# A change to a kernel

A Trainium2 kernel in Tile. Each change is traced through the code before it is run; then its result is given, and at the end why.

## The inputs

From the reference program:

~~~python
D_MODEL = 1024
BATCH = 1
SEQ = 1024
DEPTH = 1
CHUNK = 64
EPS = 1e-6
N_BRANCH = 2
CONV_DIM = D_MODEL
CONV_WIDTH = 3
SSM_EXPAND = 2
D_SSM = SSM_EXPAND * D_MODEL
SSM_HEAD_DIM = 64
SSM_HEADS = D_SSM // SSM_HEAD_DIM
SSM_GROUPS = 8
SSM_STATE = 128
SSM_CONV_WIDTH = 4
SSM_CONV_DIM = D_SSM + 2 * SSM_GROUPS * SSM_STATE
DT_MIN = 1e-3
DT_MAX = 1e-1
D_FF = 4 * D_MODEL
N_MOD = 6
kernel_name = "hybrid_shortconv_ssd_gated_trunk"
_drawn_inputs = setup_inputs
def setup_inputs(seed: int = 0) -> dict:
    key = jax.random.key(seed)
    ks = jax.random.split(key, 24)
    d_proj = sum(proj_sizes())
    f32 = jnp.float32
    def nrm(k, shape, scale):
        return jax.random.normal(k, shape, f32) * scale
    dt0 = jnp.exp(jax.random.uniform(ks[10], (DEPTH, SSM_HEADS), f32,
                                     np.log(DT_MIN), np.log(DT_MAX)))
    dt_bias = dt0 + jnp.log(-jnp.expm1(-dt0))
    return {
        "x": nrm(ks[0], (BATCH, SEQ, D_MODEL), 1.0),
        "c": nrm(ks[1], (BATCH, D_MODEL), 1.0),
        "w_ada": nrm(ks[2], (DEPTH, D_MODEL, N_MOD * D_MODEL), 0.5 * D_MODEL ** -0.5),
        "b_ada": nrm(ks[3], (DEPTH, N_MOD * D_MODEL), 0.02),
        "ln1": 1.0 + nrm(ks[4], (DEPTH, D_MODEL), 0.1),
        "ln2": 1.0 + nrm(ks[5], (DEPTH, D_MODEL), 0.1),
        "w_in": nrm(ks[6], (DEPTH, D_MODEL, d_proj), D_MODEL ** -0.5),
        "conv_w": nrm(ks[7], (DEPTH, CONV_WIDTH, CONV_DIM), CONV_WIDTH ** -0.5),
        "ssm_conv_w": nrm(ks[8], (DEPTH, SSM_CONV_WIDTH, SSM_CONV_DIM), SSM_CONV_WIDTH ** -0.5),
        "ssm_conv_b": nrm(ks[9], (DEPTH, SSM_CONV_DIM), 0.01),
        "dt_bias": dt_bias,
        "a_log": jnp.log(jax.random.uniform(ks[11], (DEPTH, SSM_HEADS), f32, 1.0, 16.0)),
        "d_skip": 1.0 + nrm(ks[12], (DEPTH, SSM_HEADS), 0.1),
        "ssm_norm_w": 1.0 + nrm(ks[13], (DEPTH, D_SSM), 0.1),
        "w_conv_out": nrm(ks[14], (DEPTH, CONV_DIM, D_MODEL), CONV_DIM ** -0.5),
        "w_ssm_out": nrm(ks[15], (DEPTH, D_SSM, D_MODEL), D_SSM ** -0.5),
        "w_o": nrm(ks[16], (DEPTH, D_MODEL, D_MODEL), D_MODEL ** -0.5),
        "w_up": nrm(ks[17], (DEPTH, D_MODEL, D_FF), D_MODEL ** -0.5),
        "w_down": nrm(ks[18], (DEPTH, D_FF, D_MODEL), D_FF ** -0.5),
        "final_norm": 1.0 + nrm(ks[19], (D_MODEL,), 0.1),
    }
def setup_inputs(seed=0):
    import zlib
    import numpy as np
    out = dict(_drawn_inputs(seed))
    spreads = {}
    factors = {'ssm_conv_b': 8.0, 'd_skip': 7.332, 'ssm_norm_w': 3.407}
    for name, (base, spread) in spreads.items():
        noise = np.random.default_rng([zlib.crc32(name.encode()), seed]).standard_normal(out[name].shape)
        drawn = base * np.exp(spread * noise) if base else spread * noise
        out[name] = __import__('jax').numpy.asarray(drawn.astype(out[name].dtype))
    for name, factor in factors.items():
        out[name] = (out[name] * factor).astype(out[name].dtype)
    return out
~~~

## The kernel

This version passes the check below. Parts that the changes do not touch are left out, as marked.

~~~python
import contextlib
import concourse.bass as bass
import concourse.tile as tile
from concourse import mybir
from concourse.masks import make_identity, make_upper_triangular
F32 = mybir.dt.float32
F32R = mybir.dt.float32r
I32 = mybir.dt.int32
AF = mybir.ActivationFunctionType
ALU = mybir.AluOpType
PSUM = bass.MemoryType.PSUM
DRAM = bass.MemoryType.DRAM
P = 128
T = 1024
H = 512
KT = 8
NH = 32
NG = 8
NC_ = 8
EPS = 1e-6
RSQRT_SEED = 0x5F3759DF
NYE = 4
PARTS = ((0, 512, (1, 4, 6)), (512, 256, (1, 3, 4, 6)), (768, 256, (2, 5)))
LN1, LN2, FNORM = 0, 8, 16
CONVW = 24
SCW = CONVW + 24
SCB = SCW + 128
SNW = SCB + 32
BADA = SNW + 16
DSK = BADA + 48
NPAR = DSK + 16
def hybrid_trunk(tc, xT, par, hrows, crow, wada1, wada2, win, wdt, wco, wso, wo, wup, wdt_, wdn, out):
    nc = tc.nc
    pe, act, dve, pool, sp = nc.tensor, nc.scalar, nc.vector, nc.gpsimd, nc.sync
    def tt(o, a, b, op, eng=dve):
        return eng.tensor_tensor(out=o, in0=a, in1=b, op=op)
    def stt(o, a, s, b, op0, op1):
        return dve.scalar_tensor_tensor(out=o, in0=a, scalar=s, in1=b, op0=op0, op1=op1)
    def tsc(o, a, s1, s2, op0, op1, eng=dve):
        return eng.tensor_scalar(out=o, in0=a, scalar1=s1, scalar2=s2, op0=op0, op1=op1)
    hs = [slice(0, H), slice(H, T)]
    cp = tc.alloc_tile_pool(name="const", bufs=1)
    wp = tc.alloc_tile_pool(name="weights", bufs=4)
    dp = tc.alloc_tile_pool(name="scratch", bufs=1, space=DRAM)
    cp2 = tc.alloc_tile_pool(name="const2", bufs=1, side="right")
    mm = tc.alloc_tile_pool(name="mm", bufs=4, space=PSUM)
    prm = cp.tile([P, NPAR], F32, name="prm")
    ident = cp.tile([P, P], F32, name="ident")
    tri = cp.tile([P, P], F32, name="tri")
    ones = cp.tile([P, P], F32, name="ones")
    onec = cp.tile([P, P], F32R, name="onec")
    mcol = cp.tile([P, 48], F32, name="mcol")
    s1c = cp.tile([P, 8], F32, name="s1c")
    s2c = cp.tile([P, 8], F32, name="s2c")
    g1c = cp.tile([P, 8], F32, name="g1c")
    cp.tile([P, 24], F32, name="lpad")
    dcs = cp2.tile([P, 64], F32, name="dc")
    rp = tc.alloc_tile_pool(name="rpad", bufs=1, side="right")
    rp.tile([P, 24], F32, name="rpad")
    gl_d = dp.tile([16, P, T], F32, name="gl_d")
    y_d = dp.tile([16, P, T], F32, name="y_d")
    at_d = dp.tile([8, P, T], F32, name="at_d")
    s_d = dp.tile([8, P, T], F32, name="s_d")
    ac_d = dp.tile([NH, T], F32, name="ac_d")
    ssq_d = dp.tile([NG, T], F32, name="ssq_d")
    rst_d = dp.tile([NG, T], F32, name="rst_d")
    x1_d = dp.tile([8, P, T], F32, name="x1_d")
    hid_d = dp.tile([8, P, T], F32, name="hid_d")
    op_d = dp.tile([3, 4, P, 7, H], F32, name="op_d")
    z_d = dp.tile([16, P, T], F32, name="z_d")
    yc_d = dp.tile([8, P, T], F32, name="yc_d")
    def load_raw(src):
        raw = wp.tile([P, T], F32, name="wraw", bufs=3)
        sp.dma_start(raw, src)
        return raw
    def load_w(src, raw=None, eng=dve):
        if raw is None:
            raw = load_raw(src)
        hi = wp.tile([P, T], F32R, name="whi")
        act.copy(hi, raw)
        lo = wp.tile([P, T], F32R, name="wlo")
        tt(lo, raw, hi.bitcast(F32), ALU.subtract, eng=eng)
        return hi, lo
    def split(hi, lo, src):
        act.copy(hi, src)
        tt(lo, src, hi.bitcast(F32), ALU.subtract)
    def shift_split(hi, lo, src, col):
        act.activation(hi, src, AF.Identity, bias=col)
        return stt(lo, src, col, hi.bitcast(F32), ALU.add, ALU.subtract)
    last_mm = [None]
    def mm3(outs, wh, wl, xh, xl, start, stop):
        for o, h_, l_ in zip(outs, xh, xl):
            pe.matmul(o, lhsT=wh, rhs=h_, start=start, stop=False)
            pe.matmul(o, lhsT=wh, rhs=l_, start=False, stop=False)
        for o, h_ in zip(outs, xh):
            last_mm[0] = pe.matmul(o, lhsT=wl, rhs=h_, start=False, stop=stop)
    def proj(w, xh, xl, nk=KT, base=0, halves=(0, 1), width=H):
        wh, wl = w
        ps = [mm.tile([P, H], F32, name="mm")[:, :width] for _ in halves]
        for k in range(nk):
            c0 = base + k * P
            mm3(ps, wh[:, c0:c0 + P], wl[:, c0:c0 + P], [xh[k][h] for h in halves], [xl[k][h] for h in halves],
                k == 0, k == nk - 1)
        return ps
    def gtile(g):
        return 40 + 6 * g
    def tops_of(x4, c2, dc):
        t11, t12, t21, t22 = x4
        tt(t11, t12, t11, ALU.subtract)
        stt(t12, t22, dc, t12, ALU.add, ALU.subtract)
        stt(t22, t22, c2, t11, ALU.add, ALU.subtract)
        stt(t21, t21, c2, t22, ALU.add, ALU.subtract)
        return t11, t22, t12, t21
    def strassen_pair(tp_, w0, w1, X, evac, keep=True):
        a, b, c, d = [mm.tile([P, H], F32, name="mm") for _ in range(4)]
        r0, r1 = load_raw(w0), load_raw(w1)
        k1, k2 = hs
        def prod(o, w, i, x, first, last):
            for k in range(4):
                s_ = slice(i * H + k * P, i * H + k * P + P)
                for j, (l_, r_) in enumerate(((w[0], x[k][0]), (w[0], x[k][1]), (w[1], x[k][0]))):
                    last_mm[0] = pe.matmul(o, lhsT=l_[:, s_], rhs=r_, start=first and k == j == 0,
                                           stop=k == 3 and j == 2, skip_group_check=True)
        def wsplit(src, n=T):
            hi = wp.tile([P, T], F32R, name="whi")[:, :n]
            act.copy(hi, src)
            lo = wp.tile([P, T], F32R, name="wlo")[:, :n]
            tt(lo, src, hi.bitcast(F32), ALU.subtract)
            return hi, lo
        wa = wsplit(r0)
        s12 = tp_.tile([P, T], F32, name="s12", bufs=1)
        s34 = tp_.tile([P, T], F32, name="s34", bufs=1)
# ... lines 133 to 139 left out
        cu, cq = [tp_.tile([P, H], F32, name=n) for n in ("cu", "cq")]
# ... lines 141 to 152 left out
        cy = tp_.tile([P, H], F32, name="cy") if keep else cq
# ... lines 154 to 158 left out
    def rsqrt_eps(tp, src, scale, shape, tag):
        if shape[1] <= 8:
            n = shape[1]
            a = tp.tile([P, 32], F32, name=tag)
            m, r, t = a[:, 0:n], a[:, n:2 * n], a[:, 2 * n:3 * n]
        else:
            m, r, t = [tp.tile(shape, F32, name=tag + i) for i in "mrt"]
# ... lines 166 to 173 left out
    class Stats:
        def __init__(self, tp, pp, eng, nsum, tag=0, width=H):
            self.tp, self.pp, self.eng, self.nsum, self.tag, self.w = tp, pp, eng, nsum, tag, width
            self.n = 0
        def cols(self, sq, first, last):
            if first:
                self.st = self.pp.tile([P, H], F32, name="st")
            for j in range(self.w // P):
                pe.matmul(self.st[:, j:j + 1], lhsT=sq[:, j * P:j * P + P], rhs=ones[:, 0:1],
                          start=first and j == 0, stop=last, skip_group_check=True)
        def add(self, src):
            n, self.n = self.n, self.n + 1
            acc = self.nsum and n == 0
            s_ = self.tp.tile([P, H], F32, name="sacc" if acc else f"ssq{self.tag}", bufs=2)[:, :self.w]
# ... lines 188 to 196 left out
            if n == 7:
# ... lines 198 to 200 left out
                dg = self.tp.tile([P, 4, P], F32, name="sdg", bufs=1)[:, 0:nb, :]
                self.dg = tt(dg, ident.unsqueeze(1).broadcast_to([P, nb, P]), r.unsqueeze(2).broadcast_to([P, nb, P]), ALU.mult)
                self.rb = self.pp.tile([P, H], F32, name="st")[:, :self.w]
                pe.matmul(self.rb, lhsT=ones, rhs=dg.rearrange("p j t -> p (j t)"), start=True, stop=True)
    d0 = tc.alloc_tile_pool(name="dtc", bufs=1, side="right")
    dt_t = d0.tile([P, NC_, NH], F32, name="dt_t")
    de_t = d0.tile([P, NC_, NH], F32, name="de_t")
    acum = d0.tile([P, NC_, NH], F32, name="acum")
    edec = d0.tile([P, NC_, NH], F32, name="edec")
    hw = d0.tile([P, 128], F32, name="hw")
    hb = d0.tile([P, 64], F32, name="hb")[:, 0:32]
    z2 = d0.tile([P, NC_ * NH], F32, name="z2")
    up = tc.alloc_tile_pool(name="u", bufs=1, side="right")
    uh = [[up.tile([P, H], F32R, name=f"uh{k}{h}") for h in (0, 1)] for k in range(KT)]
    ul = [[up.tile([P, H], F32R, name=f"ul{k}{h}") for h in (0, 1)] for k in range(KT)]
    cbp = tc.alloc_tile_pool(name="cbp", bufs=1)
    glp = tc.alloc_tile_pool(name="glp", bufs=2)
    xk = {k: tc.alloc_tile_pool(name=f"xk{k}", bufs=1) for k in (3, 2, 1, 0)}
    p0x = tc.alloc_tile_pool(name="p0x", bufs=1)
    p0w = tc.alloc_tile_pool(name="p0w", bufs=4)
    p0 = tc.alloc_tile_pool(name="p0", bufs=2)
    ps0 = tc.alloc_tile_pool(name="ps0", bufs=2, space=PSUM)
    cb = cbp.tile([P, T], F32, name="cb")
    ct = glp.tile([P, T], F32, name="ct", tag="glt")
    dve.memset(ones, 1.0)
    dve.tensor_copy(onec, ones)
    make_identity(nc, ident)
    make_upper_triangular(nc, tri, val=1.0, diag=True)
    crw = glp.tile([1, T], F32, name="crw", tag="glt")
    block = nc.cur_bb.bb.instructions
    head = len(block)
    sp.dma_start(crw, crow)
    sp.dma_start(prm, par)
    rows_c = [mm.tile([P, H], F32, name="mm") for _ in (0, 1)]
    wps = mm.tile([P, H], F32, name="mm")
    def warm(n):
        for _ in range(n):
            pe.matmul(wps[:, 0:P], lhsT=ones, rhs=ones, start=True, stop=True)
    warm(3)
    for h in (0, 1):
        pe.matmul(rows_c[h], lhsT=ones[0:1, :], rhs=crw[:, hs[h]], start=True, stop=True)
    xt = [[xk[k % 4].tile([P, H], F32, name=f"x{k}{h}") for h in (0, 1)] for k in range(KT)]
    wa = {}
    def load_x(h):
        for k in range(KT):
            sp.dma_start(xt[k][h], xT[k, :, hs[h]])
    def load_ada(j):
        for q in (1, 0):
            wa[j, q] = p0.tile([P, T], F32, name="wada", bufs=4)
            sp.dma_start(wa[j, q], wada1[j, :, q])
    whs, wls, raws = [], [], []
    def load_f(f):
        raws.append(load_raw(win[f]))
        pl, nh, nl, n = (wp, "whi", "wlo", None) if f < 4 else (p0w, "whx", "wlx", None)
        whs.append(pl.tile([P, T], F32R, name=nh, bufs=n))
        wls.append(pl.tile([P, T], F32R, name=nl, bufs=n))
    def halves_of(f):
        act.copy(whs[f], raws[f])
        act.mul(wls[f], raws[f], -1.0)
        pool.dma_start(wls[f], win[f], accum_op=ALU.add)
    def gemv(w_, o):
        return dve.tensor_tensor_reduce(out=w_, in0=w_, in1=cb, scale=0.5, scalar=prm[:, BADA + o:BADA + o + 1],
                                        op0=ALU.mult, op1=ALU.add, accum_out=mcol[:, o:o + 1])
    load_x(0)
    load_ada(0)
    for f in range(3):
        load_f(f)
    load_ada(1)
    for f in range(3, 6):
        load_f(f)
    load_ada(2)
    accs = {}
    def square(h, k):
        sq = p0.tile([P, H], F32, name="ssq" if k else "sacc", bufs=2 if k else 1)
        act.activation(sq, xt[k][h], AF.Square)
        if k:
            tt(accs[h], accs[h], sq, ALU.add)
        else:
            accs[h] = sq
    st = ps0.tile([P, H], F32, name="st")
    def sums(h):
        for j in range(4):
            pe.matmul(st[:, 4 * h + j:4 * h + j + 1], lhsT=accs[h][:, j * P:j * P + P], rhs=ones[:, 0:1],
                      start=h == j == 0, stop=True, skip_group_check=True)
    def root(h):
        r = rsqrt_eps(p0, st[:, 4 * h:4 * h + 4], 1.0 / T, [P, 4], "nst")
        dg = p0.tile([P, 4, P], F32, name="sdg", tag="ssq", bufs=2)
        tt(dg, ident.unsqueeze(1).broadcast_to([P, 4, P]), r.unsqueeze(2).broadcast_to([P, 4, P]), ALU.mult)
        return dg
    def spread(dg):
        ps = ps0.tile([P, H], F32, name="st")
        pe.matmul(ps, lhsT=ones, rhs=dg.rearrange("p j t -> p (j t)"), start=True, stop=True)
        return ps
    def keep_rb(ps):
        rb = p0x.tile([P, H], F32, name=f"rb{len(rbs)}")
        act.copy(rb, ps)
        rbs.append(rb)
    def scale_col(j):
        gemv(wa[j, 1], 8 + j)
        stt(s1c[:, j:j + 1], mcol[:, 8 + j:9 + j], 1.0, prm[:, LN1 + j:LN1 + j + 1], ALU.add, ALU.mult)
    def scaled(j, h, rb=None):
        x_ = xt[j][h]
        stt(x_, x_, s1c[:, j:j + 1], rbs[h] if rb is None else rb, ALU.mult, ALU.mult)
    def shift_hi(j, h):
        act.activation(uh[j][h], xt[j][h], AF.Identity, bias=mcol[:, j:j + 1])
    def shift_lo(j, h):
        return stt(ul[j][h], xt[j][h], mcol[:, j:j + 1], uh[j][h].bitcast(F32), ALU.add, ALU.subtract)
    sps = {}
    def part(js, fs, h, kinds=(0, 1, 2)):
        for f in fs:
            if (f, h) not in sps:
                pl, nm = (mm, "mm") if (f < 4) == (h == 0) else (ps0, "sx" if f % 4 < 2 else "st")
                sps[f, h] = pl.tile([P, H], F32, name=nm)
        for j in js:
            for f in fs:
                for i in kinds:
                    w_, v_ = ((whs, uh), (whs, ul), (wls, uh))[i]
                    pe.matmul(sps[f, h], lhsT=w_[f][:, j * P:j * P + P], rhs=v_[j][h], start=j == i == 0,
                              stop=j == KT - 1 and i == 2, skip_group_check=True)
    def gl_half(f, h):
        t = glp.tile([P, T], F32, name="glt")
        for i in (0, 1):
            act.activation(t[:, hs[i]], sps[f + i, h], AF.Tanh, scale=0.5)
            act.dma_start(gl_d[f + i][:, hs[h]], t[:, hs[i]])
    rbs = []
    warm(9)
    for k in range(KT):
        square(0, k)
    for h in (0, 1):
        act.activation(ct[:, hs[h]], rows_c[h], AF.Tanh, scale=0.5)
        stt(cb[:, hs[h]], ct[:, hs[h]], 1.0, rows_c[h], ALU.add, ALU.mult)
    sums(0)
    warm(8)
    halves_of(0)
    dg = root(0)
    ps = spread(dg)
    halves_of(1)
    warm(10)
    scale_col(0)
    scaled(0, 0, ps)
    keep_rb(ps)
    gemv(wa[0, 0], 0)
    shift_hi(0, 0)
    halves_of(2)
    halves_of(3)
    for j in range(1, KT):
        scale_col(j)
        shift_lo(j - 1, 0)
        if j == 1:
            for i in (0, 1):
                part((0,), range(4), 0, (i,))
        scaled(j, 0)
        gemv(wa[j, 0], j)
        shift_hi(j, 0)
        if j == 1:
            load_ada(3)
            load_x(1)
            halves_of(4)
        if j == 2:
            load_ada(4)
            load_f(6)
            load_f(7)
            part((1,), range(4), 0, (0, 1))
            part((0, 1), range(4), 0, (2,))
            halves_of(5)
        if j == 3:
            load_ada(5)
            part((2,), range(4), 0)
            part((0, 1, 2), (4, 5), 0, (0, 1))
            square(1, 0)
            square(1, 1)
            halves_of(6)
        if j == 4:
            load_ada(6)
            part((3,), range(4), 0)
            part((3,), (4, 5), 0, (0, 1))
            part((0, 1, 2, 3), (4, 5), 0, (2,))
            for k in (2, 3, 4):
                square(1, k)
            halves_of(7)
            part((0, 1, 2, 3), (6,), 0, (0, 1))
        if j == 5:
            load_ada(7)
            part((4,), range(6), 0)
            part((4,), (6,), 0, (0, 1))
            for k in (5, 6, 7):
                square(1, k)
            part((0, 1, 2, 3, 4), (6,), 0, (2,))
            sums(1)
        if j == 6:
            part((5,), range(7), 0)
            dg = root(1)
        if j == 7:
            keep_rb(spread(dg))
            part((6,), range(7), 0)
            part(range(7), (7,), 0)
    shift_lo(7, 0)
    part((7,), range(8), 0)
    scaled(0, 1)
    for j in range(KT):
        shift_hi(j, 1)
        if j < KT - 1:
            scaled(j + 1, 1)
        rdy = shift_lo(j, 1)
        if j < 4:
            gl_half(2 * j, 0)
        part((j,), range(4, 8), 1)
    for f in (0, 2):
        for f_ in (f, f + 1):
            part(range(KT), (f_,), 1)
    last_of = {}
    pinned = {e_.engine for e_ in (pe, act, dve, sp)}
    for i_ in block[head:]:
        if i_.engine in pinned:
            if i_.engine in last_of:
                tc.add_manual_dep(i_, last_of[i_.engine].name, mybir.DependencyInfo(
# ... lines 417 to 420 left out
    p0.release()
    p0w.release()
    p0x.release()
    tks, X = [], {n: [] for n in ("11", "21", "22", "T1", "T2", "T3", "T4")}
    dc1 = dcs[:, 8:12]
    tt(dc1, mcol[:, 4:8], mcol[:, 0:4], ALU.subtract)
    for k in range(4):
        tks.append(tc.alloc_tile_pool(name=f"tk{k}", bufs=1, side="right", reuse_waits="tile"))
        with tc.issue_after(rdy.ins):
            ts4 = tops_of(xt[k] + xt[k + 4], mcol[:, 4 + k:5 + k], dc1[:, k:k + 1])
        for i, t in enumerate(ts4):
            o = [tks[-1].tile([P, H], F32R, name=f"t{i}{j}") for j in (0, 1)]
# ... lines 433 to 438 left out
    p0d = tc.alloc_tile_pool(name="p0d", bufs=1, reuse_waits="tile")
    wdr = p0d.tile([P, KT, NH], F32, name="wdr")
    sp.dma_start(wdr, wdt)
    wd = p0d.tile([P, KT, 2 * NH], F32R, name="wd")
    act.copy(wd[:, :, 0:NH], wdr)
    tt(wd[:, :, NH:2 * NH], wdr, wd[:, :, 0:NH].bitcast(F32), ALU.subtract)
    dtT = p0d.tile([2 * NH, T], F32, name="dtT", tag="dact")
    for h in (0, 1):
        ps = ps0.tile([P, H], F32, name="st")
# ... lines 448 to 451 left out
    sel = p0d.tile([2 * NH, NH], F32, name="sel")
    tt(sel, ident[:2 * NH, 0:NH], ident[:2 * NH, NH:2 * NH], ALU.add)
    ps = ps0.tile([P, H], F32, name="st")
# ... lines 455 to 460 left out
    pe1 = tc.alloc_tile_pool(name="pe1", bufs=2, reuse_waits="tile")
    gem = iter(range(32))
    def gemvs(n):
        for _, i in zip(range(n), gem):
            w_ = pe1.tile([P, T + 32], F32, name="wv", bufs=1)[:, 0:T]
            pool.dma_start(w_, wada2[i])
            gemv(w_, 16 + i)
    def as3(a):
        return a.rearrange("p (c h) -> p c h", c=NC_)
    def dt_chain():
        dc_ = pe1.tile([P, T + 32], F32, name="wv", bufs=1)
# ... lines 472 to 477 left out
        act.activation(ev, ev, AF.Exp, scale=-1.0)
# ... lines 479 to 493 left out
    for f in range(8, 16, 2):
        ts_ = [glp.tile([P, T], F32, name="glt") for _ in (0, 1)]
        def gl_ev(i, h, src):
            act.activation(ts_[i][:, hs[h]], src, AF.Tanh, scale=0.5)
# ... lines 498 to 504 left out
    for g in range(NG):
        ts_ = [glp.tile([P, T], F32, name="glt") for _ in (0, 1)]
        def z_ev(i, h, src):
            t = ts_[i][:, hs[h]]
            act.activation(t, src, AF.Tanh, scale=0.5)
            stt(t, t, 1.0, src, ALU.add, ALU.mult)
# ... lines 511 to 516 left out
    def taps(o, v, f):
        w0 = CONVW + 3 * f
        act.mul(o, v[:, 2:2 + T], prm[:, w0 + 2:w0 + 3])
        for j in (1, 0):
            stt(o, v[:, j:j + T], prm[:, w0 + j:w0 + j + 1], o, ALU.mult, ALU.add)
    for f0 in range(0, NYE, 2):
        ys_ = []
        for f in (f0, f0 + 1):
            y = glp.tile([P, T], F32, name="glt")
            v = pe1.tile([P, T + 32], F32, name="wv", bufs=1)
            pool.memset(v[:, 0:2], 0.0)
            keep = {}
            def v_ev(i, h, src):
                if (i, h) == (1, 1):
                    keep[0] = src
                elif (i, h) == (0, 0):
                    act.copy(y[:, hs[0]], src)
                else:
                    tt(v[:, 2 + H * h:2 + H * h + H], src, keep[0] if h else y[:, hs[0]], ALU.mult)
# ... lines 536 to 538 left out
        def y_ev(i, h, src):
            tt(ys_[i][:, hs[h]], src, ys_[i][:, hs[h]], ALU.mult)
# ... lines 541 to 544 left out
    for p_ in reversed(tks):
        p_.release()
    p0e = tc.alloc_tile_pool(name="p0e", bufs=1, reuse_waits="tile")
    ps1 = tc.alloc_tile_pool(name="ps1", bufs=2, space=PSUM)
    with tc.issue_after(last_mm[0].ins):
        strict = p0e.tile([P, P], F32, name="strict")
        tsc(strict, tri, -1.0, 1.0, ALU.mult, ALU.add)
        ps = ps1.tile([P, H], F32, name="st")
        pe.matmul(ps[:, :C2], lhsT=tri, rhs=z2, start=True, stop=True)
        act.copy(acum.rearrange("p c h -> p (c h)"), ps[:, :C2])
        ps = ps1.tile([P, H], F32, name="st")
        pe.matmul(ps[:, :C2], lhsT=strict, rhs=z2, start=True, stop=True)
        pe.matmul(ps[:, C2:2 * C2], lhsT=ones, rhs=z2, start=True, stop=True)
        v = p0e.tile([P, C2], F32, name="v")
# ... lines 559 to 561 left out
        acT = p0e.tile([NH, T], F32, name="acT", tag="dact")
        for h in (0, 1):
            ps = ps1.tile([P, H], F32, name="st")
# ... lines 565 to 572 left out
    p2g = [tc.alloc_tile_pool(name=f"p2g{i}", bufs=1, reuse_waits="tile") for i in (0, 1)]
    p2 = tc.alloc_tile_pool(name="p2", bufs=2, reuse_waits="tile")
    p2t = tc.alloc_tile_pool(name="p2t", bufs=2, reuse_waits="tile")
    pcf = tc.alloc_tile_pool(name="pcf", bufs=2, reuse_waits="tile")
    psA = tc.alloc_tile_pool(name="psA", bufs=2, space=PSUM)
    psB = tc.alloc_tile_pool(name="psB", bufs=1, space=PSUM)
    psC = tc.alloc_tile_pool(name="psC", bufs=1, space=PSUM)
    def xbc_tile(win_i, ci, dst):
        ps = proj(load_w(win[win_i]), uh, ul)
        raw = p2t.tile([P, T + 3], F32, name="raw")
# ... lines 583 to 585 left out
        a = p2t.tile([P, T], F32, name="cacc")
# ... lines 587 to 592 left out
    def proj_group(g):
        pg = p2g[g % 2]
        xs = pg.tile([P, 2, T], F32, name="xs")
        bf = pg.tile([P, T], F32, name="bf")
        cf = pg.tile([P, T], F32, name="cf")
        b = gtile(g)
        xbc_tile(b + 0, 2 * g, xs[:, 0, :])
        xbc_tile(b + 1, 2 * g + 1, xs[:, 1, :])
        xbc_tile(b + 2, 16 + g, bf)
        xbc_tile(b + 3, 24 + g, cf)
        return xs, bf, cf
    def ssd_group(g, xs, bf, cf, prev):
        state = None
        for c in range(NC_):
            cs = slice(c * P, c * P + P)
            acb = p2.tile([P, 4, P], F32, name="acb")
            sp.dma_start(acb, ac_d[4 * g:4 * g + 4, cs].partition_broadcast(P))
            A = psA.tile([P, 512], F32, name="A")
# ... lines 611 to 614 left out
            smk = p2.tile([P, P], F32, name="smk")
            tt(smk, A[:, 0:P], tri, ALU.mult)
            xd = p2.tile([P, 4, 64], F32, name="xd")
            xq = A[:, 128:384].rearrange("p (r k) -> p r k", r=4)
            tt(xd, xq, dt_t[:, c, 4 * g:4 * g + 4].unsqueeze(2).broadcast_to([P, 4, 64]), ALU.mult)
            if c < NC_ - 1:
                bt = p2.tile([P, P], F32, name="bt")
                act.copy(bt, A[:, 384:512])
                xe = p2.tile([P, 4, 64], F32, name="xe")
                tt(xe, xq, de_t[:, c, 4 * g:4 * g + 4].unsqueeze(2).broadcast_to([P, 4, 64]), ALU.mult)
            seg = p2.tile([P, 4, P], F32, name="seg")
# ... lines 626 to 630 left out
            Bk = psB.tile([P, 512], F32, name="B")
# ... lines 632 to 636 left out
            if c > 0:
# ... lines 638 to 641 left out
                ebc = p2.tile([P, 2, P], F32, name="ebc")
                for q in (0, 1):
                    act.activation(ebc[64 * q:64 * q + 64], acb[64 * q:64 * q + 64, q::2, :], AF.Exp)
                t1 = p2.tile([P, 2, P], F32, name="t1")
# ... lines 646 to 653 left out
            if c < NC_ - 1:
                C = psC.tile([P, H], F32, name="C")[:, 0:256]
                last = pe.matmul(C, lhsT=bt, rhs=xe.rearrange("p r k -> p (r k)"), start=True, stop=True)
                ns = p2.tile([P, 4, 64], F32, name="state")
# ... lines 658 to 666 left out
            if c == 5:
                zs = [p2.tile([P, T], F32, name="zs") for _ in (0, 1)]
# ... lines 669 to 677 left out
    def finish(prev, last):
# ... lines 679 to 682 left out
        for h in (0, 1):
            sqh, sql = [p2.tile([P, H], F32R, name=n, bufs=1) for n in ("sqh", "sql")]
            split(sqh, sql, zs[0][:, hs[h]])
            row = p2.tile([1, H], F32, name="row", bufs=1)
            ps = psC.tile([P, H], F32, name="C")
# ... lines 688 to 692 left out
    def rstd(i):
        sq = p2.tile([32, P], F32, name="sq", bufs=1)
        sp.dma_start(sq, ssq_d[4 * i:4 * i + 4].rearrange("g (c t) -> (g c) t", t=P))
        r = rsqrt_eps(p2, sq, 1.0 / 1024.0, [32, P], "y")
        tsc(r, r, 0.5, None, ALU.mult, ALU.bypass)
        act.dma_start(rst_d[4 * i:4 * i + 4].rearrange("g (c t) -> (g c) t", t=P), r)
    def conv_tile(f):
        ccs = pcf.tile([P, T], F32, name="ccs")
        v = pcf.tile([P, T + 2], F32, name="vv")
        pool.memset(v[:, 0:2], 0.0)
        cps = proj(load_w(win[16 + 3 * f]), uh, ul)
# ... lines 704 to 713 left out
    def drive(gen):
        try:
            next(gen)
            return None
        except StopIteration as e:
            return e.value
# ... lines 720 to 730 left out
    yy = tc.alloc_tile_pool(name="yy", bufs=8, side="right", reuse_waits="tile")
    yc = []
    for f in range(8):
        ccs = pcf.tile([P, T], F32, name="ccs")
        sp.dma_start(ccs, yc_d[f])
        y = yy.tile([P, 2, T], F32R, name="ys")
# ... lines 737 to 741 left out
    gp = tc.alloc_tile_pool(name="gp", bufs=3, side="right", reuse_waits="tile")
    gen = ssd_group(NG - 1, *cur, prev)
    prev = None
    for f in range(8):
        drive(gen)
        gt = gp.tile([P, T], F32, name="gt")
        sp.dma_start(gt, gl_d[f])
        ps = proj(load_w(wco[f]), ych, ycl)
# ... lines 750 to 753 left out
    p4 = tc.alloc_tile_pool(name="p4", bufs=2, side="right", reuse_waits="tile")
# ... lines 755 to 757 left out
    for b in range(4):
        yh, yl = [], []
        for k in range(4):
            kk = 4 * b + k
            if k % 2 == 0:
                rb_ = p4.tile([P, T], F32, name="rb", bufs=1)
                sp.dma_start(rb_, rst_d[kk // 2].partition_broadcast(P))
            yr = p4.tile([P, T], F32, name="yr")
            sp.dma_start(yr, y_d[kk])
            stt(yr, yr, prm[:, SNW + kk:SNW + kk + 1], rb_, ALU.mult, ALU.mult)
            ys = yy.tile([P, 2, T], F32R, name="ys")
# ... lines 769 to 771 left out
        if b == 1:
            for p_ in (psC, psB, psA, p2, p2g[1], p2g[0]):
                p_.release()
            sl = tc.alloc_tile_pool(name="slots", bufs=17, reuse_waits="tile")
            p5 = tc.alloc_tile_pool(name="p5", bufs=2, side="right", reuse_waits="tile")
        for f in range(8):
            if f % 2 == 0:
                w = load_w(wso[b, f // 2])
            if b == 0:
# ... lines 781 to 784 left out
                gt = gp.tile([P, T], F32, name="gt")
# ... lines 786 to 790 left out
            if b > 1:
                gt = gp.tile([P, T], F32, name="gt")
                sp.dma_start(gt, gl_d[8 + f])
            if b == 2:
                pc = p5.tile([P, T], F32, name="pc")
                sp.dma_start(pc, at_d[f])
            ps = proj(w, yh, yl, nk=4, base=(f % 2) * 512)
            for h in (0, 1):
                if b == 1:
                    at[f][h] = sl.tile([P, H], F32, name=f"s{h}")
# ... lines 801 to 807 left out
                if b == 3:
# ... lines 809 to 811 left out
                    mh[f][h] = sl.tile([P, H], F32R, name=f"s{h}")
                    ml[f][h] = sl.tile([P, H], F32R, name=f"s{h}")
# ... lines 814 to 819 left out
    xp = tc.alloc_tile_pool(name="x1", bufs=1, side="right", reuse_waits="tile")
    p6 = tc.alloc_tile_pool(name="p6", bufs=2, side="right", reuse_waits="tile")
    tp = tc.alloc_tile_pool(name="tops", bufs=1, reuse_waits="tile")
    pst = tc.alloc_tile_pool(name="pst", bufs=2, space=PSUM)
    x1 = [[None, None] for _ in range(8)]
    u2 = [[None, None] for _ in range(8)]
    for h in (0, 1):
        st = Stats(p6, pst, pool, 7)
        for f in range(8):
            x_ = xp.tile([P, H], F32, name=f"x{f}{h}")
# ... lines 830 to 835 left out
        for k in range(8):
            x_ = x1[k][h]
            stt(x_, x_, s2c[:, k:k + 1], st.rb, ALU.mult, ALU.mult)
            u2[k][h] = [sl.tile([P, H], F32R, name=f"s{h}") for _ in (0, 1)]
# ... lines 840 to 842 left out
    for h in (0, 1):
        for i in range(4):
            ps, = proj(ws[i], u2h, u2l, halves=(h,))
            r = p6.tile([P, H], F32, name="hid0", bufs=3)
            act.activation(r, ps, AF.Relu)
            act.activation(r, r, AF.Square)
            pool.dma_start(hid_d[i, :, hs[h]], r)
    X = {n: [] for n in ("11", "21", "22", "T1", "T2", "T3", "T4")}
    tt(dcs[:, 0:4], mcol[:, 28:32], mcol[:, 24:28], ALU.subtract)
    for k in range(4):
        for i, t in enumerate(tops_of(x1[k] + x1[k + 4], mcol[:, 28 + k:29 + k], dcs[:, k:k + 1])):
            o = [(sl.tile([P, H], F32R, name="s1") if i == 3 else tp.tile([P, H], F32R, name=f"t{i}{k}{j}")) for j in (0, 1)]
            split(*o, t)
            X[f"T{i + 1}"].append(o)
        X["11"].append(u2[k][0])
        X["21"].append(u2[k + 4][0])
        X["22"].append(u2[k + 4][1])
    p6.release()
    xp.release()
    ph = tc.alloc_tile_pool(name="hids", bufs=3, side="right", reuse_waits="tile")
    pe_ = tc.alloc_tile_pool(name="up", bufs=2, side="right", reuse_waits="tile")
    def stage(src):
        hr = ph.tile([P, 2, H], F32, name="hr")
        pool.dma_start(hr, src)
        return hr
    def stage_hid(i):
        return stage(hid_d[i].rearrange("p (h t) -> p h t", h=2))
    ups = [(8 * s + k, 8 * s + k + 4, s, k) for s in range(3) for k in range(4)] + [(28, 29, 3, 4), (30, 31, 3, 6)]
    for i0, i1, s, k in ups:
        hp = pe_.tile([P, 7, H], F32, name="hp")
        def up_evac(i, h, src):
            r = hp[:, 2 * i + h, :]
            act.activation(r, src, AF.Relu)
            act.activation(r, r, AF.Square)
        strassen_pair(pe_, wup[i0], wup[i1], X, up_evac, keep=False)
        if s == 3:
            for i in (0, 1):
                pool.dma_start(hid_d[k + i], hp[:, 2 * i:2 * i + 2, :].rearrange("p h t -> p (h t)"))
            continue
        x11, x12, x21, x22, t1, t2, t4 = [hp[:, i, :] for i in range(7)]
        tt(t1, x12, x11, ALU.subtract)
        tt(x12, x22, x12, ALU.subtract)
        tt(t2, x22, t1, ALU.subtract)
        tt(t4, x21, t2, ALU.subtract)
        st_ = pool.dma_start(op_d[s, k], hp)
        if (s, k) == (2, 2):
            with tc.issue_after(st_.ins):
                hrs = [stage_hid(i) for i in range(2)]
# ... lines 891 to 893 left out
    op = tc.alloc_tile_pool(name="ops", bufs=5, reuse_waits="tile")
    xp = tc.alloc_tile_pool(name="x2", bufs=1, reuse_waits="tile")
    ds = tc.alloc_tile_pool(name="ds", bufs=4, side="right", reuse_waits="tile")
    x1 = [[xp.tile([P, H], F32, name=f"y{f}{h}") for h in (0, 1)] for f in range(8)]
    cus = [xp.tile([P, H], F32, name=f"c{p}") for p in range(4)]
    def operand(srcs):
        t = op.tile([P, 2, 4, H], F32R, name="op")
        for q, s_ in enumerate(srcs):
            split(t[:, 0, 2 * q:2 * q + 2, :], t[:, 1, 2 * q:2 * q + 2, :], s_())
        return t
    def hid_block(b):
        hh, hl = [], []
        for j in (0, 1):
            t = operand([lambda i=4 * b + 2 * j + q: hrs.pop(0) if hrs else stage_hid(i) for q in (0, 1)])
            for q in (0, 1):
                hh.append([t[:, 0, 2 * q + h, :] for h in (0, 1)])
                hl.append([t[:, 1, 2 * q + h, :] for h in (0, 1)])
        return hh, hl
    def gate(f, h, src):
        stt(x1[f][h], src, mcol[:, 40 + f:41 + f], x1[f][h], ALU.mult, ALU.add)
    hh, hl = hid_block(0)
    for f in range(8):
        if f % 2 == 0:
            w = load_w(wdn[0, f // 2])
        for h in (0, 1):
            sp.dma_start(x1[f][h], x1_d[f, :, hs[h]])
        ps = proj(w, hh, hl, nk=4, base=(f % 2) * 512)
        for h in (0, 1):
            gate(f, h, ps[h])
    def raw_of(s, parts):
        r = ds.tile([P, 2, H], F32, name="dr")
        for i, (f, k) in enumerate(parts):
            sp.dma_start(r[:, i, :], wdt_[s, f, :, hs[k]])
        return [r[:, i, :] for i in range(len(parts))]
    for s in range(3):
        bank, s12 = [None] * 4, [None] * 4
        def piece(n, p):
            f0, f1 = 2 * p, 2 * p + 1
            if n < 2:
                return raw_of(s, [(f0, n)])[0], wdt_[s, f0, :, hs[n]]
            if n == 6:
                return raw_of(s, [(f1, 1)])[0], wdt_[s, f1, :, hs[1]]
            if n == 2:
                a21, a22 = raw_of(s, [(f1, 0), (f1, 1)])
                a11, = raw_of(s, [(f0, 0)])
                s12[p] = ds.tile([P, 2, H], F32, name="s12")
# ... lines 940 to 944 left out
            v = ds.tile([P, H], F32, name="s34", bufs=3)
# ... lines 946 to 952 left out
        for n, blk in enumerate((0, 2, 5, 4, 3, 1, 6)):
            t = operand([lambda q=q: stage(op_d[s, 2 * q:2 * q + 2, :, blk, :].rearrange("k p t -> p k t")) for q in (0, 1)])
            first = n in (0, 2, 3, 5)
            for q in (0, 1):
                wh = wp.tile([P, T], F32R, name="whi")
                wl = wp.tile([P, T], F32R, name="wlo")
# ... lines 959 to 966 left out
                for i in (0, 1):
                    p = 2 * q + i
                    if first:
                        bank[p] = mm.tile([P, H], F32, name="mm")
                    o = bank[p]
                    for k in range(4):
                        c_ = slice(i * H + k * P, i * H + k * P + P)
                        for j, (l_, r_) in enumerate(((wh, 0), (wh, 1), (wl, 0))):
                            pe.matmul(o, lhsT=l_[:, c_], rhs=t[:, r_, k, :], start=first and k == j == 0,
                                      stop=k == 3 and j == 2, skip_group_check=True)
                    if n == 0 and s == 0:
                        act.copy(cus[p], o)
                    elif n in (0, 2):
                        tt(cus[p], o, cus[p], ALU.add)
                    else:
                        gate(2 * p + (n in (3, 5, 6)), int(n in (3, 4, 5)), o)
    for p in range(4):
# ... lines 984 to 986 left out
    p7 = tc.alloc_tile_pool(name="p7", bufs=2, side="right", reuse_waits="tile")
    hh, hl = hid_block(1)
    ws = [load_w(wdn[1, i]) for i in range(4)]
    for t0, tw, onpool in PARTS:
        h, o = t0 // H, t0 % H
        win_ = slice(o, o + tw)
        st = Stats(p7, pst, pool, 6, width=tw)
        xs_ = [x1[f][h][:, win_] for f in range(8)]
        for f in range(8):
            ps, = proj(ws[f // 2], [[v[h][:, win_]] for v in hh], [[v[h][:, win_]] for v in hl],
                       nk=4, base=(f % 2) * 512, halves=(0,), width=tw)
            stt(xs_[f], ps, mcol[:, 40 + f:41 + f], xs_[f], ALU.mult, ALU.add)
            st.add(xs_[f])
            if f in onpool:
                act.mul(xs_[f], xs_[f], prm[:, FNORM + f:FNORM + f + 1])
        rbs_ = p7.tile([P, H], F32, name="ut")[:, :tw]
        act.copy(rbs_, st.rb)
        for f in range(8):
            if f in onpool:
                tt(xs_[f], xs_[f], rbs_, ALU.mult, eng=pool)
            else:
                stt(xs_[f], xs_[f], prm[:, FNORM + f:FNORM + f + 1], st.rb, ALU.mult, ALU.mult)
            (sp if f % 2 else act).dma_start(out[f, :, t0:t0 + tw], xs_[f])
    for p_ in (pst, xp, op, p7, ph, rp, cp2, mm, dp, wp, cp):
        p_.release()
def kernel(**inputs):
    import numpy as np
    import concourse.bacc as bacc
    from concourse.bass_utils import run_bass_kernel_spmd
    a = {k: np.asarray(v) for k, v in inputs.items()}
    D = 1024
    def cols(v):
        v = np.asarray(v)
        return v.reshape(-1, P).T
    def tiles(w, kt=KT):
        k, f = w.shape
        return np.ascontiguousarray(w.reshape(k // P, P, f // P, P).transpose(2, 1, 0, 3)).reshape(f // P, P, k)
    def kblocks(w):
        k, f = w.shape
        r = w.reshape(k // 512, 4, P, f // 256, 2, P)
        return np.ascontiguousarray(r.transpose(0, 3, 2, 4, 1, 5)).reshape(k // 512, f // 256, P, 1024)
    x = a["x"][0]
    wada = a["w_ada"][0]
    bada = a["b_ada"][0]
    w_in = a["w_in"][0]
    par = np.concatenate([
        cols(a["ln1"][0]), cols(a["ln2"][0]), cols(a["final_norm"]),
        a["conv_w"][0].reshape(3, 8, P).transpose(2, 1, 0).reshape(P, 24),
        a["ssm_conv_w"][0].reshape(4, 32, P).transpose(2, 1, 0).reshape(P, 128),
        cols(a["ssm_conv_b"][0]), cols(a["ssm_norm_w"][0]), cols(bada),
        cols(np.repeat(a["d_skip"][0], 64)),
    ], axis=1)
    order = [w_in[:, 0:2048]]
    for f in range(8):
        for base in (3072, 4096, 2048):
            order.append(w_in[:, base + 128 * f:base + 128 * f + 128])
    for g in range(8):
        order.append(w_in[:, 7168 + 256 * g:7168 + 256 * g + 256])
        order.append(w_in[:, 9216 + 128 * g:9216 + 128 * g + 128])
        order.append(w_in[:, 10240 + 128 * g:10240 + 128 * g + 128])
        order.append(w_in[:, 5120 + 256 * g:5120 + 256 * g + 256])
    adaT = wada.T.reshape(6, 8, P, D)
    arrays = {
        "xT": x.T.reshape(8, P, T),
        "par": par,
        "hrows": np.stack([a["dt_bias"][0], a["a_log"][0]]),
        "crow": a["c"],
        "wada1": adaT[0:2].transpose(1, 2, 0, 3),
        "wada2": adaT[2:].reshape(32, P, D),
        "win": tiles(np.concatenate(order, axis=1)),
        "wdt": w_in[:, 11264:].reshape(8, P, 32).transpose(1, 0, 2),
        "wco": tiles(a["w_conv_out"][0]),
        "wso": kblocks(a["w_ssm_out"][0]),
        "wo": tiles(a["w_o"][0]),
        "wup": tiles(a["w_up"][0]),
        "wdt_": np.stack([tiles(a["w_down"][0][1024 * i:1024 * i + 1024]) for i in range(3)]),
        "wdn": kblocks(a["w_down"][0][3072:]),
    }
    arrays = {f"in_{k}": np.ascontiguousarray(v) for k, v in arrays.items()}
    nc = bacc.Bacc("TRN2", target_bir_lowering=False, num_devices=1, dynamic_dma_scratch_size=4096)
    aps = [nc.dram_tensor(k, v.shape, mybir.dt.from_np(v.dtype), kind="ExternalInput").ap() for k, v in arrays.items()]
    out = nc.dram_tensor("out_T", (8, P, T), F32, kind="ExternalOutput").ap()
    with tile.TileContext(nc, schedule_with_timeline_sim=True) as tc:
        hybrid_trunk(tc, *aps, out)
    r = run_bass_kernel_spmd(nc, [arrays], core_ids=[0])
    o = r.results[0]["out_T"]
    return np.ascontiguousarray(o.reshape(D, T).T).reshape(1, T, D)
~~~

## The check

Each version is built for the chip and then run in the instruction-level simulator with its race detector on. The run must end, and the outputs must be finite and agree with the reference within bounds. A version can fail by a data race, a semaphore race, a deadlock, NaN or inf, wrong values, a read of memory that it has not written, or a refusal by the build. The simulator fills memory that was never written with NaN and refuses most reads of bytes that still belong to an earlier tile. Tile gives a tile its slot at its first write; tiles of one tag take their slots in the order in which the code first writes them, while other ready work may be reordered; a deadlock over slots is found when the kernel is built.

## Change 1, to the kernel above

~~~diff
--- before.py
+++ after.py
@@ -1,4 +1,5 @@
 import contextlib
+import itertools
 import concourse.bass as bass
 import concourse.tile as tile
 from concourse import mybir
@@ -28,8 +29,9 @@
 SNW = SCB + 32
 BADA = SNW + 16
 DSK = BADA + 48
-NPAR = DSK + 16
-def hybrid_trunk(tc, xT, par, hrows, crow, wada1, wada2, win, wdt, wco, wso, wo, wup, wdt_, wdn, out):
+CCOL = DSK + 16
+NPAR = CCOL + 8
+def hybrid_trunk(tc, xT, par, hrows, crow, wada1, wadak, wada2, win, wdt, wco, wso, wo, wup, wdt_, wdn, out):
     nc = tc.nc
     pe, act, dve, pool, sp = nc.tensor, nc.scalar, nc.vector, nc.gpsimd, nc.sync
     def tt(o, a, b, op, eng=dve):
@@ -250,25 +252,35 @@
             sp.dma_start(wa[j, q], wada1[j, :, q])
     whs, wls, raws = [], [], []
     def load_f(f):
-        raws.append(load_raw(win[f]))
+        raws.append(wp.tile([P, T], F32, name="wraw", bufs=3))
+        (sp if f < 3 else pool).dma_start(raws[f], win[f])
         pl, nh, nl, n = (wp, "whi", "wlo", None) if f < 4 else (p0w, "whx", "wlx", None)
         whs.append(pl.tile([P, T], F32R, name=nh, bufs=n))
         wls.append(pl.tile([P, T], F32R, name=nl, bufs=n))
-    def halves_of(f):
+    def high(f):
         act.copy(whs[f], raws[f])
+    def low(f):
+        tt(wls[f], raws[f], whs[f].bitcast(F32), ALU.subtract)
+    def low_by_dma(f):
         act.mul(wls[f], raws[f], -1.0)
         pool.dma_start(wls[f], win[f], accum_op=ALU.add)
     def gemv(w_, o):
         return dve.tensor_tensor_reduce(out=w_, in0=w_, in1=cb, scale=0.5, scalar=prm[:, BADA + o:BADA + o + 1],
                                         op0=ALU.mult, op1=ALU.add, accum_out=mcol[:, o:o + 1])
     load_x(0)
-    load_ada(0)
+    wk = []
+    for q in (1, 0):
+        wk.append(p0w.tile([P, T], F32, name=f"wk{q}", tag="whx"))
+        sp.dma_start(wk[-1], wadak[:, q])
     for f in range(3):
         load_f(f)
     load_ada(1)
-    for f in range(3, 6):
-        load_f(f)
     load_ada(2)
+    load_x(1)
+    def first_col(n):
+        for k in range(KT):
+            pe.matmul(cps[:, n:n + 1], lhsT=wk[n][:, k * P:k * P + P], rhs=ccol[:, k:k + 1], start=k == n == 0,
+                      stop=k == KT - 1, skip_group_check=True)
     accs = {}
     def square(h, k):
         sq = p0.tile([P, H], F32, name="ssq" if k else "sacc", bufs=2 if k else 1)
@@ -277,6 +289,8 @@
             tt(accs[h], accs[h], sq, ALU.add)
         else:
             accs[h] = sq
+    def scale_of(j):
+        stt(s1c[:, j:j + 1], mcol[:, 8 + j:9 + j], 1.0, prm[:, LN1 + j:LN1 + j + 1], ALU.add, ALU.mult)
     st = ps0.tile([P, H], F32, name="st")
     def sums(h):
         for j in range(4):
@@ -297,7 +311,7 @@
         rbs.append(rb)
     def scale_col(j):
         gemv(wa[j, 1], 8 + j)
-        stt(s1c[:, j:j + 1], mcol[:, 8 + j:9 + j], 1.0, prm[:, LN1 + j:LN1 + j + 1], ALU.add, ALU.mult)
+        scale_of(j)
     def scaled(j, h, rb=None):
         x_ = xt[j][h]
         stt(x_, x_, s1c[:, j:j + 1], rbs[h] if rb is None else rb, ALU.mult, ALU.mult)
@@ -324,71 +338,98 @@
             act.dma_start(gl_d[f + i][:, hs[h]], t[:, hs[i]])
     rbs = []
     warm(9)
+    cc = cp.tile([P, 8], F32, name="cc")
+    ccol = cp.tile([P, 8], F32, name="ccol")
+    act.activation(cc, prm[:, CCOL:CCOL + 8], AF.Tanh, scale=0.5)
+    stt(ccol, cc, 1.0, prm[:, CCOL:CCOL + 8], ALU.add, ALU.mult)
+    cps = mm.tile([P, H], F32, name="mm")
     for k in range(KT):
         square(0, k)
+    first_col(0)
     for h in (0, 1):
         act.activation(ct[:, hs[h]], rows_c[h], AF.Tanh, scale=0.5)
         stt(cb[:, hs[h]], ct[:, hs[h]], 1.0, rows_c[h], ALU.add, ALU.mult)
     sums(0)
+    first_col(1)
+    high(0)
+    high(1)
+    dg = root(0)
+    for n, o in ((0, 8), (1, 0)):
+        stt(mcol[:, o:o + 1], cps[:, n:n + 1], 0.5, prm[:, BADA + o:BADA + o + 1], ALU.mult, ALU.add)
+    scale_of(0)
+    ps = spread(dg)
     warm(8)
-    halves_of(0)
-    dg = root(0)
-    ps = spread(dg)
-    halves_of(1)
-    warm(10)
-    scale_col(0)
+    low(0)
     scaled(0, 0, ps)
+    shift_hi(0, 0)
     keep_rb(ps)
-    gemv(wa[0, 0], 0)
-    shift_hi(0, 0)
-    halves_of(2)
-    halves_of(3)
+    high(2)
+    load_f(3)
+    low(1)
+    load_f(4)
+    for i in (0, 1, 2):
+        part((0,), (0, 1), 0, (i,))
+    part((0,), (2,), 0, (0, 1))
     for j in range(1, KT):
         scale_col(j)
         shift_lo(j - 1, 0)
-        if j == 1:
-            for i in (0, 1):
-                part((0,), range(4), 0, (i,))
         scaled(j, 0)
         gemv(wa[j, 0], j)
+        if j == 1:
+            load_ada(3)
+            high(3)
+            part((0,), (3,), 0, (0, 1))
+            low(2)
+            part((0,), (2,), 0, (2,))
+            load_f(5)
         shift_hi(j, 0)
         if j == 1:
-            load_ada(3)
-            load_x(1)
-            halves_of(4)
+            high(4)
         if j == 2:
             load_ada(4)
+            part((1,), range(3), 0)
+            part((1,), (3,), 0, (0, 1))
+            low(3)
+            part((0, 1), (3,), 0, (2,))
+            part((0, 1), (4,), 0, (0, 1))
             load_f(6)
-            load_f(7)
-            part((1,), range(4), 0, (0, 1))
-            part((0, 1), range(4), 0, (2,))
-            halves_of(5)
+            high(5)
         if j == 3:
             load_ada(5)
             part((2,), range(4), 0)
-            part((0, 1, 2), (4, 5), 0, (0, 1))
+            part((2,), (4,), 0, (0, 1))
+            low(4)
+            part((0, 1, 2), (4,), 0, (2,))
+            part((0, 1, 2), (5,), 0, (0, 1))
+            load_f(7)
+            high(6)
+            low_by_dma(6)
             square(1, 0)
             square(1, 1)
-            halves_of(6)
         if j == 4:
             load_ada(6)
-            part((3,), range(4), 0)
-            part((3,), (4, 5), 0, (0, 1))
-            part((0, 1, 2, 3), (4, 5), 0, (2,))
-            for k in (2, 3, 4):
+            part((3,), range(5), 0)
+            part((3,), (5,), 0, (0, 1))
+            low(5)
+            part((0, 1, 2, 3), (5,), 0, (2,))
+            high(7)
+            low_by_dma(7)
+            for k in (2, 3):
                 square(1, k)
-            halves_of(7)
             part((0, 1, 2, 3), (6,), 0, (0, 1))
         if j == 5:
             load_ada(7)
             part((4,), range(6), 0)
             part((4,), (6,), 0, (0, 1))
-            for k in (5, 6, 7):
+            for k in (4, 5):
                 square(1, k)
-            part((0, 1, 2, 3, 4), (6,), 0, (2,))
+        if j == 6:
+            part((5,), range(6), 0)
+            part((5,), (6,), 0, (0, 1))
+            for k in (6, 7):
+                square(1, k)
             sums(1)
-        if j == 6:
-            part((5,), range(7), 0)
+            part((0, 1, 2, 3, 4, 5), (6,), 0, (2,))
             dg = root(1)
         if j == 7:
             keep_rb(spread(dg))
@@ -887,17 +928,18 @@
         st_ = pool.dma_start(op_d[s, k], hp)
         if (s, k) == (2, 2):
             with tc.issue_after(st_.ins):
-                hrs = [stage_hid(i) for i in range(2)]
+                hrs = [stage_hid(i) for i in range(3)]
     pe_.release()
     tp.release()
     sl.release()
-    op = tc.alloc_tile_pool(name="ops", bufs=5, reuse_waits="tile")
     xp = tc.alloc_tile_pool(name="x2", bufs=1, reuse_waits="tile")
+    ops = [tc.alloc_tile_pool(name=f"ops{i}", bufs=n, reuse_waits="tile") for i, n in enumerate((2, 2, 1))]
+    ring = itertools.cycle((1, 1, 2, 0, 0))
     ds = tc.alloc_tile_pool(name="ds", bufs=4, side="right", reuse_waits="tile")
     x1 = [[xp.tile([P, H], F32, name=f"y{f}{h}") for h in (0, 1)] for f in range(8)]
     cus = [xp.tile([P, H], F32, name=f"c{p}") for p in range(4)]
     def operand(srcs):
-        t = op.tile([P, 2, 4, H], F32R, name="op")
+        t = ops[next(ring)].tile([P, 2, 4, H], F32R, name="op")
         for q, s_ in enumerate(srcs):
             split(t[:, 0, 2 * q:2 * q + 2, :], t[:, 1, 2 * q:2 * q + 2, :], s_())
         return t
@@ -1007,7 +1049,7 @@
             else:
                 stt(xs_[f], xs_[f], prm[:, FNORM + f:FNORM + f + 1], st.rb, ALU.mult, ALU.mult)
             (sp if f % 2 else act).dma_start(out[f, :, t0:t0 + tw], xs_[f])
-    for p_ in (pst, xp, op, p7, ph, rp, cp2, mm, dp, wp, cp):
+    for p_ in (pst, *reversed(ops), xp, p7, ph, rp, cp2, mm, dp, wp, cp):
         p_.release()
 def kernel(**inputs):
     import numpy as np
@@ -1034,7 +1076,7 @@
         a["conv_w"][0].reshape(3, 8, P).transpose(2, 1, 0).reshape(P, 24),
         a["ssm_conv_w"][0].reshape(4, 32, P).transpose(2, 1, 0).reshape(P, 128),
         cols(a["ssm_conv_b"][0]), cols(a["ssm_norm_w"][0]), cols(bada),
-        cols(np.repeat(a["d_skip"][0], 64)),
+        cols(np.repeat(a["d_skip"][0], 64)), cols(a["c"]),
     ], axis=1)
     order = [w_in[:, 0:2048]]
     for f in range(8):
@@ -1052,6 +1094,7 @@
         "hrows": np.stack([a["dt_bias"][0], a["a_log"][0]]),
         "crow": a["c"],
         "wada1": adaT[0:2].transpose(1, 2, 0, 3),
+        "wadak": np.stack([wada[:, 1024 * q:1024 * q + P].reshape(8, P, P) for q in (0, 1)]).transpose(2, 0, 1, 3).reshape(P, 2, D),
         "wada2": adaT[2:].reshape(32, P, D),
         "win": tiles(np.concatenate(order, axis=1)),
         "wdt": w_in[:, 11264:].reshape(8, P, 32).transpose(1, 0, 2),
~~~

### Trace

1. The hunks in order.
   - `import itertools`.
   - `CCOL = DSK + 16`, `NPAR = CCOL + 8`: `prm` widens from 288 to 296 columns. The signature gains `wadak`.
   - `load_f`: loads for f >= 3 move to the Pool queue. `halves_of` becomes `high`, `low` and `low_by_dma`.
   - `load_ada(0)` becomes two `wk` tiles of tag `whx` in `p0w`. `load_x(1)` moves earlier, and `first_col` writes PSUM `cps`.
   - `scale_of` is split out of `scale_col`.
   - The opening schedule changes: `cc`, `ccol`, `cps`, and new places for `high`, `low`, `load_f` and `part`.
   - `hrs` holds three staged tiles. `op` becomes pools `ops0..2` with 2, 2 and 1 slots, picked by `ring`, and released after `pst`.
   - Host: `cols(a["c"])` joins `par`, and `wadak` is built.

2. Host layout and arguments. `wadak` goes from [q, k, kp, m] through `transpose(2, 0, 1, 3)` to [kp, q, k, m], so `wk[n][:, k*P:k*P+P]` is a [kp, m] stationary block. `ccol[:, k]` holds (tanh(c/2) + 1)·c for c at 128k + kp. `wk[0]` is q=1, matching `(0, 8)`, the scale column. The dict order places `wadak` between `wada1` and `wada2`, as the signature does. This closes.

3. `first_col` flags. `start=k == n == 0` is true once, for n=0, k=0. The Trainium skill's PSUM page says such a matmul clears the written bits over the bank and its quadrants. Column 1 then finds clear bits, overwrites at k=0 and adds for k=1..7. The DVE `stt` that reads `cps` comes after both calls. SBUF fp32 operands to the PE and a PSUM input to DVE are legal. This closes.

4. PSUM slots of tag `mm` (4). First writes run rows_c0, rows_c1, `wps`, `cps`, then `sps[0,0]` to `sps[3,0]`. The fifth to eighth need rows_c (freed by the `cb` writes), `wps` (last used in `warm(8)`) and `cps` (freed by the `mcol` writes). All of those uses precede the first `part`. No circular wait.

5. Slots of `wraw` (3). `load_f(3)` needs `low(0)`, `load_f(4)` needs `low(1)`, `load_f(5)` needs `low(2)`, `load_f(6)` needs `low(3)`, `load_f(7)` needs `low(4)`. Each `low` stands before its load. In tag `whx` the order is wk1, wk0, whs4, whs5, whs6, whs7; whs6 reuses wk1's slot after `first_col(0)`. In `wada`, `load_ada(3)` comes after both gemvs of j=1, and `load_ada(7)` at j=5 after those of j=5. These close.

6. Space in the opening phase, bytes per partition:
   - left: cp 3680, wp 45056, cbp 4096, glp 8192, xk 32768, p0x 4096, p0w 32768, p0 22784 (wada 16384, ssq 4096, sacc 2048, nst 256);
   - right: 352, d0 5888, u 65536.

   The sum is 225216 against 229376 - 4096 = 225280, so 64 bytes remain from the printed tiles. `rsqrt_eps` is partly left out, so no finding rests here.

7. Does every `part` find its operands written? Kind 0 reads `whs, uh`; kind 1 reads `whs, ul`; kind 2 reads `wls, uh`. The first new trip stands before the j loop:
   `for i in (0, 1, 2): part((0,), (0, 1), 0, (i,))`, then `part((0,), (2,), 0, (0, 1))`.
   - i=0 reads `whs[0]`, `whs[1]` and `uh[0][0]`. `high(0)`, `high(1)` and `shift_hi(0, 0)` stand above. Closed.
   - i=2 reads `wls[0]` and `wls[1]`; `low(0)` and `low(1)` stand above. Closed.
   - i=1 reads `ul[0][0]`. Who writes it?

8. The writer of `ul[j][h]` in this part is `shift_lo`, `stt(ul[j][h], xt[j][h], ...)`. Between `scaled(0, 0, ps)` and these `part` calls stand `shift_hi(0, 0)`, `keep_rb(ps)`, `high(2)`, `load_f(3)`, `low(1)` and `load_f(4)`. `shift_hi` writes `uh` only; `low` writes `wls`, the weight's low half, not `ul`. The only call for (0, 0) is `shift_lo(j - 1, 0)` at j=1 inside the loop, which follows in program order. Before the change the kind-1 `part` sat under `if j == 1`, after that same `shift_lo`; the hoist left the producer behind.

   Could the scheduler repair it? Tile draws dependencies from the order of tracing. A read traced before any write has no producer, and the later `shift_lo` becomes a write after that read. The PE matmul therefore cannot wait for the data, and the pinned orders keep PE and DVE each in program order. `ul[0][0]` has never been written when `pe.matmul(sps[0,0], rhs=ul[0][0])` runs. Nor does the tile have its slot yet, since a slot is given at the first write.

9. Remaining `part` calls. f=3 gets kinds 0 and 1 for j=0 at loop j=1 (after `high(3)` and `shift_lo(0)`), j=1 at loop j=2, then kind 2 for both after `low(3)`. f=6 gets kinds 0 and 1 for 0..3, 4 and 5, then kind 2 for 0..5 at loop j=6, and from j=6 all kinds. Each (j, f, kind) occurs once, with `stop` on j=7, i=2. Only the hoisted kind-1 reads, for f=0, 1 and 2, lack their producer.

10. Tail. `hrs.pop(0)` yields blocks 0, 1, 2 in the order `hid_block(0)` asks; `stage_hid(3)` then takes hr0's slot after its split. `ring` gives pools 1,1,2,0,0 repeatedly; 2 + 21 + 2 = 25 operands, reuse five operands apart in every pool. The last two fall on both slots of `ops0`. Release runs ops2, ops1, ops0, xp, the reverse of allocation. These close; `piece` is partly left out and nothing rests on it.

11. The fault of steps 7 and 8 comes first and holds on every schedule: three matmuls take `ul[0][0]` before its only producer is traced. The forecast is a read of memory never written. If the bytes were let through, NaN fill would follow; a refusal by the builder for a tile without a slot is the less likely form.

Verdict before the run: it reads memory that it has not written, or goes out of bounds (chance of passing: 3 in 100).

### Result

The version was refused by the build.

~~~text
ValueError: Not enough space for pool "p0" with 22.25 kb per partition, max_allocated=0 in MemoryType.SB. There was 22.15625 kb per partition left
  Pool allocated at kernel.py:223
  line 1113, in kernel: hybrid_trunk(tc, *aps, out)
  line 1053, in hybrid_trunk: p_.release()
~~~

## Trying a fix

The build wants 22.25 kb for pool "p0", that is 22784 bytes: `wada` 16384, `ssq` 4096, `sacc` 2048, `nst` 256. It finds 22.15625 kb, 22688 bytes, so 96 are missing. The change added exactly 96 to `cp`: 32 by widening `prm` from 288 to 296 columns and 32 each for `cc` and `ccol`. Step 6 listed the sizes correctly but assumed 160 bytes more than the build offers. A repair must return the 96 bytes: `dcs` is already allocated and its first printed use comes later, so it can hold c, `cc` and `ccol`, and `prm` can stay at 288 columns. This is better than shrinking tiles that left-out lines use. The fault of steps 7 and 8 is still behind this one: `ul[0][0]` needs its `shift_lo` before the hoisted `part` calls.

~~~diff
--- before.py
+++ after.py
@@ -47,5 +47,5 @@
     cp2 = tc.alloc_tile_pool(name="const2", bufs=1, side="right")
     mm = tc.alloc_tile_pool(name="mm", bufs=4, space=PSUM)
-    prm = cp.tile([P, NPAR], F32, name="prm")
+    prm = cp.tile([P, CCOL], F32, name="prm")
     ident = cp.tile([P, P], F32, name="ident")
     tri = cp.tile([P, P], F32, name="tri")
@@ -233,5 +233,6 @@
     head = len(block)
     sp.dma_start(crw, crow)
-    sp.dma_start(prm, par)
+    sp.dma_start(prm, par[:, 0:CCOL])
+    sp.dma_start(dcs[:, 0:8], par[:, CCOL:NPAR])
     rows_c = [mm.tile([P, H], F32, name="mm") for _ in (0, 1)]
     wps = mm.tile([P, H], F32, name="mm")
@@ -339,8 +340,7 @@
     rbs = []
     warm(9)
-    cc = cp.tile([P, 8], F32, name="cc")
-    ccol = cp.tile([P, 8], F32, name="ccol")
-    act.activation(cc, prm[:, CCOL:CCOL + 8], AF.Tanh, scale=0.5)
-    stt(ccol, cc, 1.0, prm[:, CCOL:CCOL + 8], ALU.add, ALU.mult)
+    cin, cc, ccol = [dcs[:, 8 * i:8 * i + 8] for i in range(3)]
+    act.activation(cc, cin, AF.Tanh, scale=0.5)
+    stt(ccol, cc, 1.0, cin, ALU.add, ALU.mult)
     cps = mm.tile([P, H], F32, name="mm")
     for k in range(KT):
@@ -368,4 +368,5 @@
     low(1)
     load_f(4)
+    shift_lo(0, 0)
     for i in (0, 1, 2):
         part((0,), (0, 1), 0, (i,))
@@ -373,5 +374,6 @@
     for j in range(1, KT):
         scale_col(j)
-        shift_lo(j - 1, 0)
+        if j > 1:
+            shift_lo(j - 1, 0)
         scaled(j, 0)
         gemv(wa[j, 0], j)
~~~

`cp` returns to its former 3584 bytes, so `p0` again has its 22784 bytes, an exact fit. Later writes of `dcs` fall on columns of `cin` and `cc`, are traced after the reads of those columns and wait for them. `ul[0][0]` is written once, before all its matmuls, and the other (j, f, kind) trips keep their producers. What remains is a fault in the rest of the change that the build error hid, such as a slot wait in the reordered opening or a layout clash in the tail pools. Chance of passing: 82 in 100.

The patched version passed the check.

The pass confirms that the 96 bytes sufficed and that nothing left in the patched version fails the check; it was not run on a chip. The patch cures the shortage by freeing space. It adds one DMA for c and moves `cc` and `ccol` out of `cp`, but keeps the early `part` calls. Dropping the filler `lpad`, which is 96 bytes of `cp`, would by the same count free as much. The `shift_lo` edits were not tested alone.

## Why change 1 failed

The rule comes from the message: a pool is placed only if its bytes fit in what the pools allocated beside it leave. Pool `cp` stays allocated beneath `p0`, so every byte added to it comes out of the space for `p0`. Before the change, by the same count, `p0` fitted with nothing to spare, and only the smaller `cp` protected it. `wk1` and `wk0` add nothing, since they share tag `whx`, whose four slots already existed.

The patch also moves `shift_lo(0, 0)` ahead of the early `part` calls. The rule there is that a read takes its data only from a write traced before it. Before the change the `part` calls under `if j == 1` stood after `shift_lo(j - 1, 0)`. The refusal came before any matmul could run, so this second fault was read from the code and not shown by a run.

On a chip. The build refuses this version, so no program exists and nothing reaches a chip.

The trace in hindsight. Step 6 went wrong. Its tile sum, 225216, recounts correctly, but "64 bytes remain" assumed that 229376 - 4096 is all available to pools. The message implies a limit of 202432 + 22688 = 225120 on the same count; the printed code does not show where the difference goes. Setting the growth of `cp` beside so thin a margin would have made space the leading risk. Step 6 instead set it aside because `rsqrt_eps` is partly left out, though its `[P, 32]` tile is printed and the figure for `p0` was right.

Steps 7 and 8 saw a genuine ordering mistake: kind 1 reads `ul[0][0]` before `shift_lo(0, 0)` is traced. Its outcome was not run. The patched version does not have it, because `shift_lo(0, 0)` now stands before the hoisted calls and the loop calls `shift_lo` only from j=2. Step 11 erred in ranking it first: the build must place the pools before any matmul executes. Step 4 also misstates the order of first writes in tag `mm`: `warm(3)` stands before the `rows_c` matmuls, so `wps` is written first, then the two `rows_c` tiles, then `cps`; its conclusion stands, since all four are last used before the first `part`.

To carry over. When a change widens or adds tiles in a long-lived pool of a nearly full kernel, sum the live pools in bytes and treat a margin smaller than the growth as a likely refusal, even if the nominal limit is not exceeded. Rank such a refusal ahead of any fault met only when the program runs.
